# A change to a kernel

A Trainium2 kernel in raw Bass. Each change is traced through the code before it is run; then its result is given, and at the end why.

## The inputs

From the reference program:

~~~python
D_MODEL = 1024
BATCH = 1
SEQ = 256
DEPTH = 2
D_FF = 2816
DN_HEADS = 4
DN_HEAD_DIM = 128
DN_KEY_DIM = DN_HEADS * DN_HEAD_DIM
DN_VAL_DIM = DN_HEADS * DN_HEAD_DIM
DN_CONV = 4
DN_CHUNK = 64
CV_CHANNELS = 512
CV_KERNEL = 31
MLA_HEADS = 4
MLA_Q_LORA = 384
MLA_KV_LORA = 256
MLA_NOPE = 128
MLA_ROPE = 64
MLA_V = 128
ATTN_BLOCK = 128
ROPE_THETA = 10000.0
N_BRANCHES = 3
DEEPNORM_ALPHA = (2 * DEPTH) ** 0.25
DEEPNORM_BETA = (8 * DEPTH) ** -0.25
NORM_EPS = 1e-5
IN_SIZES = (DN_KEY_DIM, DN_KEY_DIM, DN_VAL_DIM, DN_VAL_DIM, DN_HEADS, DN_HEADS,
            2 * CV_CHANNELS, MLA_Q_LORA, MLA_KV_LORA, MLA_ROPE, N_BRANCHES * D_MODEL)
D_IN = sum(IN_SIZES)
DEPTH_2 = 1
D_MIX = D_MODEL
D_LRU = D_MIX // 2
D_ATTN = D_MIX - D_LRU
N_LRU_BLOCKS = 8
LRU_BLOCK = D_LRU // N_LRU_BLOCKS
CONV_WIDTH = 4
LRU_C = 8.0
N_HEADS = 8
HEAD_DIM = D_ATTN // N_HEADS
MOBA_BLOCK = 256
MOBA_TOPK = 3
Q_CHUNK = 32
REL_BUCKETS = 32
REL_MAX_DIST = 128
N_GROUPS = 4
EXPERTS_PER_GROUP = 8
def setup_inputs(seed=0):
    out = dict(first_inputs(seed))
    for name, value in second_inputs(seed + 1).items():
        if name != "x":
            out[name + "_2"] = value
    return out
def setup_inputs(seed=0):
    import zlib
    import numpy as np
    out = dict(_drawn_inputs(seed))
    spreads = {}
    factors = {'b_gate': 8.0,
     'dn_a_log': 3.704,
     'dn_norm_w': 27.286,
     'cv_glu_b': 8.0,
     'cv_dw_b': 8.0,
     'cv_ln_g': 8.0,
     'cv_ln_b': 8.0,
     'cv_b_pw2': 8.0,
     'mla_q_norm_w': 8.0,
     'mla_kv_norm_w': 8.0,
     'b_ada_2': 3.498,
     'conv_b_2': 6.182,
     'w_gate_a_2': 2.793,
     'b_gate_a_2': 55.992,
     'b_gate_x_2': 8.0,
     'norm_lru_g_2': 8.0,
     'norm_attn_g_2': 8.0,
     'ln1_b_2': 2.717,
     'b_router_group_2': 56.506,
     'b_router_expert_2': 54.953,
     'ln2_b_2': 2.76}
    for name, (base, spread) in spreads.items():
        noise = np.random.default_rng([zlib.crc32(name.encode()), seed]).standard_normal(out[name].shape)
        drawn = base * np.exp(spread * noise) if base else spread * noise
        out[name] = jnp.asarray(drawn.astype(out[name].dtype))
    for name, factor in factors.items():
        out[name] = (out[name] * factor).astype(out[name].dtype)
    return out
~~~

## The kernel

This version passes the check below. Parts that the changes do not touch are left out, as marked.

~~~python
from contextlib import ExitStack
import numpy as np
import concourse.bass as bass
from concourse import mybir
F32 = mybir.dt.float32
F32R = mybir.dt.float32r
I32 = mybir.dt.int32
ALU = mybir.AluOpType
ACT = mybir.ActivationFunctionType
AX = mybir.AxisListType.X
ds = bass.ds
P = 128
T = 256
NT = T // P
D = 1024
KD = D // P
DEPTH = 2
FF = 2816
NF = FF // P
# ... lines 20 to 24 left out
QL, KVL, NOPE, ROPE, VD = 384, 256, 128, 64, 128
# ... lines 26 to 32 left out
H2 = 8
# ... lines 34 to 38 left out
BUCKETS, MAX_DIST = 32, 128
PAD = CVK - 1
RAMP = 384
# ... lines 42 to 47 left out
C_ID, C_TRI, C_LEV, C_CAUSAL = 0, 128, 256, 256 + 128 * LEVELS
# ... lines 49 to 63 left out
def shape_constants():
# ... lines 65 to 75 left out
    rel = T - 1 - np.arange(RAMP)
# ... lines 77 to 83 left out
    half = ROPE // 2
# ... lines 85 to 101 left out
JOBS = (["gv0", "gv1", "gg0", "gg1", "q0", "q1", "k0", "k1", "v0", "v1", "z0", "z1", "ab",
# ... lines 103 to 106 left out
        + ["kk0", "kk1", "qk0", "qk1", "qrT", "s0", "s1", "s2", "s3"]
        + [f"{w}{t}.{lev}" for lev in range(LEVELS) for w in ("P", "MP", "MPT") for t in range(NT)]
# ... lines 109 to 120 stand in the diff
TWO_PI = (6.28125, 0.001934051513671875, float(2 * np.pi - 6.28125 - 0.001934051513671875))
class Steps:
    def __init__(self, eng, sem):
        self.eng, self.sem, self.n = eng, sem, 0
    def step(self, ins):
        ins.then_inc(self.sem, 1)
        self.n += 1
        return self.n
    def sync(self, n=None):
        if n is None:
            n = self.n
        if n > 0:
            self.eng.wait_ge(self.sem, n)
# ... lines 134 to 136 left out
def build(nc, A, out):
    ctx = ExitStack()
    with ctx:
        def sb(name, shape, dt=F32):
            return ctx.enter_context(nc.sbuf_tensor(name, shape, dt))
        names = {}
        def S(name):
            if name not in names:
                names[name] = ctx.enter_context(nc.semaphore(name))
            return names[name]
        cst = sb("cst", [P, C_ALL])
        ones = sb("ones", [P, P])
        h = sb("h", [P, NT, D])
        hT = sb("hT", [P, KD, T])
# ... lines 151 to 155 left out
        R2 = sb("R2", [P, 12 * T])
# ... lines 157 to 182 left out
        cond = sb("cond", [P, 8])
        silc = sb("silc", [P, 8])
# ... lines 185 to 189 left out
        rel = sb("rel", [BUCKETS + 1, H2])
# ... lines 191 to 205 left out
        ident = cst[:, C_ID:C_ID + P]
# ... lines 207 to 262 left out
        def take(eng, job):
            eng.wait_ge(bank_full[BANK[job]], ROUND[job] + 1)
        def bank(job):
            return ps[BANK[job]]
        def read(eng, job):
            eng.wait_ge(bank_free[BANK[job]], ROUND[job] + 1)
        def free(job):
            return bank_free[BANK[job]]
# ... lines 271 to 293 left out
        def split_high(act_, n, src):
# ... lines 295 to 299 left out
            nc.scalar.activation(dst, src, ACT.Copy).then_inc(high, 1)
# ... lines 301 to 316 left out
        def rsqrt(dve, st, y, v, tmp):
            st.sync()
            st.step(dve.tensor_scalar(y.bitcast(I32), v.bitcast(I32), -0.5, 1597463007.0, ALU.mult, ALU.add))
            for _ in range(3):
                st.sync()
                st.step(dve.tensor_tensor(tmp, y, y, ALU.mult))
                st.sync()
                st.step(dve.scalar_tensor_tensor(tmp, tmp, -0.5, v, ALU.mult, ALU.mult))
# ... lines 325 to 331 stand in the diff
        pflat = pcol[:, :, :].rearrange("p a b -> p (a b)")
        hflat = phalf[:, :, :].rearrange("p a b -> p (a b)")
        modc = pflat[:, 96:144]
        rbias = pflat[:, 160:196]
        lamc = pflat[:, 200:204]
        lam1 = pflat[:, 204:208]
# ... lines 338 to 343 stand in the diff
        yl, xc = cvu, cvg
        gate_a, gate_x = qnT, knT
# ... lines 346 to 351 left out
        diag = kdec
        g1row = kt[:, :, :, :].rearrange("p t h j -> p (t h j)")
        g2row = vt[:, :, :, :].rearrange("p t h j -> p (t h j)")
        q2T = kT[:, :, :, :].rearrange("p t h j -> p (t h j)").rearrange("p (c t) -> p c t", c=4)
        k2T = kbT[:, :, :, :].rearrange("p t h j -> p (t h j)").rearrange("p (c t) -> p c t", c=4)
        v2 = qT[:, :, :, :].rearrange("p t h j -> p t (h j)")
# ... lines 358 to 373 left out
        D2 = [R1[:, 0:2048], mA[:, 0:2048]]
        E_landed = [S(f"expert_unit_landed{s}") for s in range(2)]
# ... lines 376 to 384 stand in the diff
        for u, name in enumerate(UNITS2):
            landed2.append((landed2[u - 2] if u >= 2 else 0) + (32 if name == "router" else 16))
        def land2(eng, name, n=0):
            u = [k for k, x in enumerate(UNITS2) if x == name][n]
            eng.wait_ge(E_landed[u % 2], landed2[u])
            return E[u % 2]
# ... lines 391 to 396 stand in the diff
            source = {"x_lru": w_in2[:, :, 0:512], "y_lru": w_in2[:, :, 512:1024], "q": w_in2[:, :, 1024:1536],
                      "k": w_in2[:, :, 1536:2048], "v": w_in2[:, :, 2048:2560], "w_out0": w_out2[:, :, 0:512],
                      "w_out1": w_out2[:, :, 512:1024]}
            stored = False
            n_ada = 0
            for u, name in enumerate(UNITS2):
                s = u % 2
                if u >= 2:
                    sp.wait_ge(E_free[s], u // 2)
                if name == "router":
                    sp.dma_start(E[s][:, 0:KD * 4].rearrange("p (k n) -> p k n", k=KD),
                                 A["w_router_group_2"][0].rearrange("(k p) n -> p k n", p=P)).then_inc(E_landed[s], 16)
                    sp.dma_start(E[s][:, 32:32 + KD * 32].rearrange("p (k n) -> p k n", k=KD),
                                 A["w_router_expert_2"][0].rearrange("(k p) n -> p k n", p=P)).then_inc(E_landed[s], 16)
# ... lines 411 to 415 left out
                sp.dma_start(E[s][:, 0:4096].rearrange("p (k n) -> p k n", k=KD), src).then_inc(E_landed[s], 16)
            def expert(e, s, first):
                n = MOE_FIRST + (e * 6 if first else e * 6 - 12)
                if not first:
                    slot_wait2(sp, low, n + 5)
                for x, w in enumerate(("w1_2", "w3_2")):
                    sp.dma_start(E[s][:, x * 2048:(x + 1) * 2048].rearrange("p (k n) -> p k n", k=KD),
                                 A[w][0].rearrange("e (k p) n -> e p k n", p=P)[e]).then_inc(E_landed[s], 16)
                if not first:
                    slot_wait2(sp, low, n + 11)
                sp.dma_start(D2[s].rearrange("p (k n) -> p k n", k=2),
                             A["w2_2"][0].rearrange("e (k p) n -> e p k n", p=P)[e]).then_inc(D_landed[s], 16)
            for s in range(2):
                sp.wait_ge(E_free[s], len(UNITS2) // 2)
                if s == 0:
                    sp.wait_ge(S("w2_room"), 1)
# ... lines 432 to 435 left out
            sp.wait_ge(S("out_ready"), 2)
            sp.dma_start(out.rearrange("b (t p) d -> p (b t) d", p=P), h[:, :, :]).then_inc(S("out_stored"), 16)
            sp.wait_ge(S("out_stored"), 16)
        def slot_wait2(sp, sem, n):
            sp.wait_ge(sem, n)
            sp.sem_inc(S("sp_waited"), 1)
        def second_tensor(pe, mm, turn, owed, begin, end, wide_product, tall_product):
            meet(pe, "tensor", DEPTH, Steps(pe, S("pe_steps2")))
            def features(name, jobs, rhs):
                w = land2(pe, name)
                for n, job in enumerate(jobs):
                    b = begin(job)
                    for c in range(2):
                        for k in range(KD):
                            ins = mm(b[:, c * T:(c + 1) * T], w[:, k * 512 + (2 * n + c) * P:k * 512 + (2 * n + c + 1) * P],
                                     rhs[:, k, :], k == 0, k == KD - 1)
                    end(job, ins)
# ... lines 453 to 462 stand in the diff
                    b = begin(f"{prefix}{b4}")
                    for c in range(2):
                        for t in range(NT):
                            ins = turn(b[:, c * T + t * P:c * T + (t + 1) * P], xn[:, t, (2 * b4 + c) * P:(2 * b4 + c + 1) * P])
                    end(f"{prefix}{b4}", ins)
            def row_of(jobs, sem):
                for n, job in enumerate(jobs):
                    pe.wait_ge(sem, n + 1)
                    b = begin(job)
                    for c in range(4):
                        ins = mm(b[:, c * P:(c + 1) * P], ones[:, :], diag[:, c, :], True, True)
# ... lines 474 to 480 stand in the diff
                end(f"ramp{hd}", mm(b[:, 0:RAMP], ramp_tab[0:BUCKETS + 1, hd, :], cst[0:BUCKETS + 1, C_BUCKET:C_BUCKET + RAMP],
                                    True, True))
            for n in range(4):
                ada(n)
            turn_rows("u", S("xn2_ready"))
            for n in range(4):
# ... lines 487 to 506 stand in the diff
                for pr in range(2):
                    b = begin(f"{name}{pr}")
# ... lines 509 to 514 stand in the diff
                b = begin(f"a{hd}")
                half = slice(64 * (hd % 2), 64 * (hd % 2) + 64)
                for t in range(NT):
                    n = (t + 1) * P
                    ins = mm(b[:, t * P:t * P + n], q2T[half, hd // 2, t * P:(t + 1) * P], k2T[half, hd // 2, 0:n], True, True)
                end(f"a{hd}", ins)
            pe.wait_ge(S("sq_ready"), 1)
            b = begin("rms0")
# ... lines 523 to 528 stand in the diff
                for c in range(3):
                    ins = turn(b[:, c * P:(c + 1) * P], probs2[:, hd, c * P:(c + 1) * P])
# ... lines 531 to 542 stand in the diff
            ws = [land2(pe, f"w_out{n}") for n in range(2)]
            for t in range(NT):
                for n, w in enumerate(ws):
                    b = begin(f"wo{t}{n}")
                    for k in range(KD):
                        src = lru if k < 4 else attn
                        ins = mm(b[:, :], src[:, k % 4, t * P:(t + 1) * P], w[:, k * 512:(k + 1) * 512], k == 0, k == KD - 1)
                    end(f"wo{t}{n}", ins)
# ... lines 551 to 600 left out
        def value(pe, mm, begin, end, hd):
# ... lines 602 to 604 left out
            half = slice(64 * (hd % 2), 64 * (hd % 2) + 64)
# ... lines 606 to 612 left out
        def second_scalar(act_, st, copy):
# ... lines 614 to 616 left out
            sc.activation(pflat[:, 0:96], bank("rows2")[:, 0:96], ACT.Copy).then_inc(free("rows2"), 1)
# ... lines 618 to 622 left out
            for n in range(4):
# ... lines 624 to 631 left out
                ins.then_inc(free(f"u{n}"), 1)
            act_.wait_ge(S("ramp_stored"), 16 * H2)
            skew = bass.AP(ramp_dram.tensor, P - 1, [[RAMP - 1, P], [P * RAMP, H2], [1, T]])
            act_.dma_start(toep, skew).then_inc(S("toep_landed"), 16)
            act_.wait_ge(S("xl_zero"), 1)
            for n in range(2):
# ... lines 638 to 651 stand in the diff
                    for c in (2 * n, 2 * n + 1):
                        ins = sc.activation(dst[:, c, :], bank(f"{name}{n}")[:, (c % 2) * T:(c % 2 + 1) * T], ACT.Tanh,
                                            bias=hflat[:, at + c:at + c + 1], scale=0.5)
                        if c % 2 == 0:
                            st.step(ins)
                    ins.then_inc(free(f"{name}{n}"), 1)
# ... lines 658 to 663 left out
            sc.activation(spare, gate_a[:, :, :], ACT.Tanh).then_inc(S("tanh_log_a"), 1)
            act_.wait_ge(S("gelu_in"), 1)
# ... lines 666 to 684 stand in the diff
                take(act_, f"w{n}")
                for c in (2 * n, 2 * n + 1):
                    if c == 0:
                        act_.wait_ge(S("scale2"), 1)
                    ins = sc.activation(hT[:, c, :], bank(f"w{n}")[:, (c % 2) * T:(c % 2 + 1) * T], ACT.Identity,
                                        bias=modc[:, 24 + c:25 + c], scale=modc[:, 32 + c:33 + c])
                    if c % 2 == 0:
                        st.step(ins)
                ins.then_inc(free(f"w{n}"), 1)
            st.sync()
            read(act_, "w3")
            sc.activation(hh[:, :, :], hT[:, :, :], ACT.Copy).then_inc(hT_high, 1)
# ... lines 697 to 711 left out
            def tanh(e, s):
                for fc in range(2):
# ... lines 714 to 716 left out
                    sc.activation(moe_t[fc], ps[2 * s + fc][:, 0:T], ACT.Tanh, scale=0.5).then_inc(S("moe_tanh"), 1)
# ... lines 718 to 735 left out
        def second_vector(dve, st):
            def ada(n):
                u = ada_units[n]
                w = E[u % 2]
                dve.wait_ge(E_landed[u % 2], landed2[u])
                if n >= 4:
                    take(dve, f"ada{n - 4}")
                acc = ada_acc[n % 4]
                st.step(dve.tensor_scalar(acc, w[:, 0:512], silc[:, 0:1], None, ALU.mult))
                for k in range(1, KD):
                    st.sync()
                    ins = dve.scalar_tensor_tensor(acc, w[:, k * 512:(k + 1) * 512], silc[:, k:k + 1], acc, ALU.mult, ALU.add)
# ... lines 748 to 755 stand in the diff
            def rsq(y, v, tmp):
                rsqrt(dve, st, y, v, tmp)
            dve.wait_ge(S("rel_landed"), 16)
            dve.wait_ge(S("rel_mask"), 1)
            dve.tensor_copy(ramp_tab[0:BUCKETS + 1, :, :], rel[:, :].unsqueeze(2).broadcast_to([BUCKETS + 1, H2, P])
# ... lines 761 to 783 left out
            def ada_out(n):
                take(dve, f"ada{n}")
                dve.tensor_tensor(modc[:, 4 * n:4 * n + 4], bank(f"ada{n}")[:, 0:4], pflat[:, 8 + 4 * n:12 + 4 * n], ALU.add
                                  ).then_inc(free(f"ada{n}"), 1)
# ... lines 788 to 792 left out
                return dve.scalar_tensor_tensor(xc[:, c, :], src, w, xc[:, c, :], ALU.mult, ALU.add)
            for n in range(4):
# ... lines 795 to 802 stand in the diff
                for c in range(4):
                    if k:
                        st.sync(st.n - 3)
                    if (k, c) == (CONV - 1, 3):
# ... lines 807 to 828 stand in the diff
            dve.tensor_tensor(lam2, lam, lam1, ALU.min).then_inc(S("lam_abs"), 1)
            dve.wait_ge(S("lam_ln"), 1)
# ... lines 831 to 871 left out
            def rms(job, x, at):
                take(dve, job)
                dve.tensor_scalar(rms_v, bank(job)[:, 0:T], 1.0 / DL, EPS, ALU.mult, ALU.add).then_inc(free(job), 1)
                read(dve, job)
                rsq(rms_y, rms_v, rms_t)
# ... lines 877 to 882 stand in the diff
                b = bank(f"a{hd}")
                st.step(dve.scalar_tensor_tensor(probs2[:, hd, 0:P], b[:, 0:P], HD2 ** -0.5, toep[:, hd, P:T], ALU.mult, ALU.add))
                dve.scalar_tensor_tensor(probs2[:, hd, P:3 * P], b[:, P:3 * P], HD2 ** -0.5, toep[:, hd, :], ALU.mult, ALU.add
                                         ).then_inc(free(f"a{hd}"), 1)
                read(dve, f"a{hd}")
                st.step(dve.tensor_reduce(nmax2[:, hd, 0:1], probs2[:, hd, 0:P], AX, ALU.max))
# ... lines 889 to 895 stand in the diff
                st.sync()
# ... lines 897 to 909 stand in the diff
            for half in range(2):
                take(dve, "g2b0" if half else "g1b1")
                for c in range(4):
                    at = 40 + 4 * half + c
                    ins = dve.tensor_scalar(diag[:, c, :], ident, modc[:, at:at + 1], None, ALU.mult)
# ... lines 915 to 920 left out
            for t in range(NT):
                for n in range(2):
# ... lines 923 to 926 left out
                    dve.tensor_tensor(tmp, bank(job)[:, :], g1row[:, n * 512:(n + 1) * 512], ALU.mult).then_inc(free(job), 1)
# ... lines 928 to 940 left out
            dve.tensor_tensor(hl[:, :, :], hT[:, :, :], hh[:, :, :].bitcast(F32), ALU.subtract).then_inc(hT_split, 1)
# ... lines 942 to 949 left out
            dve.tensor_tensor(logit, bank("router")[:, 0:72].rearrange("p (t n) -> p t n", t=NT),
                              rbias.unsqueeze(1).broadcast_to([P, NT, 36]), ALU.add).then_inc(free("router"), 1)
# ... lines 952 to 1069 left out
        def affine(dve, st, tiles):
            for t in tiles:
                st.step(dve.tensor_tensor(h[:, t, :], h[:, t, :], gain2, ALU.mult))
                st.sync()
# ... lines 1074 to 1096 stand in the diff
            pool.memset(xlpad[:, :, 0:CONV - 1], 0.0).then_inc(S("xl_zero"), 1)
            st.sync()
            for n, name in enumerate(("w_gate_a_2", "w_gate_x_2")):
                for b in range(H2):
                    half = slice(64 * (b % 2), 64 * (b % 2) + 64)
                    pool.dma_start(wbd[half, 4 * n + b // 2, half], A[name][0, b]).then_inc(S("wbd_landed"), 16)
            pool.wait_ge(S("p2_ready"), H2)
            for dst, name in ((gain2, "ln1_g_2"), (bias2, "ln1_b_2")):
                pool.dma_start(dst, A[name].broadcast_to([P, D])).then_inc(S("gain2_landed"), 16)
            pool.wait_ge(S("gain2_landed"), 32)
            read(pool, "rows2")
            for at, n, name in ((0, GROUPS, "b_router_group_2"), (GROUPS, EXPERTS, "b_router_expert_2")):
                pool.dma_start(rbias[:, at:at + n], A[name].broadcast_to([P, n])).then_inc(S("rbias_landed"), 16)
            pool.wait_ge(S("gain_used"), 1)
            for dst, name in ((gain2, "ln2_g_2"), (bias2, "ln2_b_2")):
                pool.dma_start(dst, A[name].broadcast_to([P, D])).then_inc(S("gain2_landed"), 16)
        block = ctx.enter_context(nc.Block())
        @block.sync
        def _(sp):
            def slot_wait(sem, n):
                sp.wait_ge(sem, n)
                sp.sem_inc(S("sp_waited"), 1)
            sp.dma_start(cst[:, :], A["const"]).then_inc(S("const_landed"), 16)
            sp.dma_start(h[:, :, :], A["x"].rearrange("b (t p) d -> p (b t) d", p=P)).then_inc(S("x_landed"), 16)
            def ffn_weights(l, f):
                wg, wu, wd = A[f"ffn{f + 1}_w_gate"], A[f"ffn{f + 1}_w_up"], A[f"ffn{f + 1}_w_down"]
                base = l * LAYER_CHUNKS + f * (FFN_CHUNKS + GATE_CHUNKS)
                def pair(i, later):
                    for s in range(2):
# ... lines 1126 to 1133 left out
                        sp.dma_start(F[s][:, 2 * D:3 * D], wd[l, cols, :]).then_inc(F_d_landed[s], 16)
# ... lines 1135 to 1139 left out
            def unit(l, u, src, cols, at=0, wait=True):
# ... lines 1141 to 1144 left out
                sp.dma_start(W[s][:, at:at + k * cols].rearrange("p (k n) -> p k n", k=k), src).then_inc(W_landed[s], 16)
# ... lines 1146 to 1168 left out
        def _(pe):
            owed = []
            def mm(out_, lhsT, rhs, start, stop):
                ins = pe.matmul(out_, lhsT, rhs, start=start, stop=stop)
                if owed:
                    ins.then_inc(owed.pop(0), 1)
                return ins
            def turn(out_, in_, n=P):
                ins = pe.transpose(out_, in_, ident[0:n, 0:n])
                if owed:
                    ins.then_inc(owed.pop(0), 1)
                return ins
            def begin(job):
                if ROUND[job]:
                    pe.wait_ge(bank_free[BANK[job]], ROUND[job])
                return ps[BANK[job]]
            def end(job, ins):
                ins.then_inc(bank_full[BANK[job]], 1)
# ... lines 1187 to 1255 left out
            def features(l, u, jobs, width, K, rhs, offs):
                land(l, u)
                for n, job in enumerate(jobs):
                    b = begin(job)
                    for c in range(2):
                        off = offs[2 * n + c]
                        for k in range(K):
                            ins = mm(b[:, c * T:(c + 1) * T], W[u % 2][:, k * width + off:k * width + off + P],
                                     rhs[:, k, :], k == 0, k == K - 1)
                    end(job, ins)
# ... lines 1266 to 1292 left out
            with pe.Fori(0, DEPTH) as l:
# ... lines 1294 to 1378 left out
                for hd in range(HEADS):
                    b = begin(f"s{hd}")
                    half = slice(64 * (hd % 2), 64 * (hd % 2) + 64)
# ... lines 1382 to 1486 left out
        def _(act_):
            sc = nc.scalar
            st = Steps(act_, S("act_steps"))
            def ffn(l, f):
                base = l * LAYER_CHUNKS + f * (FFN_CHUNKS + GATE_CHUNKS)
                turn = l * NF + f * (NF // 2)
# ... lines 1493 to 1498 left out
                def tanh(c, s):
                    act_.wait_ge(S("gu_full"), c + (f * NF + 1))
                    sc.activation(th[s], ps[4 + s][:, 0:T], ACT.Tanh, scale=0.5).then_inc(S("ffn_tanh"), 1)
# ... lines 1502 to 1519 left out
            def high_banks(n):
                sc.activation(hh[:, 2 * n:2 * n + 2, :], hT[:, 2 * n:2 * n + 2, :], ACT.Copy).then_inc(hT_high, 1)
# ... lines 1522 to 1537 left out
                        high_banks(b)
            def copy(job, dst, scale=1.0, n=512):
                take(act_, job)
# ... lines 1541 to 1554 stand in the diff
            with act_.Fori(0, DEPTH) as l:
                meet(act_, "scalar", l, st)
                ffn(l, 0)
                act_.wait_ge(S("rows_full"), 1)
                sc.activation(pcol[:, :, :], ps[6][:, 0:384].rearrange("p (a n) -> p a n", a=3),
                              ACT.Copy).then_inc(S("cols_ready"), 1)
# ... lines 1561 to 1563 left out
                for n in range(2):
# ... lines 1565 to 1570 left out
                    ins.then_inc(free(f"gg{n}"), 1)
# ... lines 1572 to 1575 left out
                for t in range(NT):
                    take(act_, f"z{t}")
                    sc.activation(z[:, t, :, :].rearrange("p a b -> p (a b)"), bank(f"z{t}")[:, :], ACT.Tanh,
                                  scale=0.5).then_inc(S("z_tanh"), 1)
                for x in range(3):
                    act_.wait_ge(S("dn_tap"), 16 * (x + 1))
                    sc.activation(dnth[:, 4 * x:4 * x + 4, :], dn[:, 4 * x:4 * x + 4, :], ACT.Tanh,
                                  scale=0.5).then_inc(S("dn_tanh"), 1)
                read(act_, "ab")
                sc.activation(beta[:, :, :], abt[:, :, 4:8], ACT.Tanh, scale=0.5).then_inc(S("beta_tanh"), 1)
# ... lines 1586 to 1598 left out
                for job, chunks in (("cqTa", (0, 1)), ("cqTb", (2,))):
                    take(act_, job)
                    for c in chunks:
                        ins = sc.activation(cqT[:, c, :], bank(job)[:, (c % 2) * T:(c % 2 + 1) * T], ACT.Copy,
                                            scale=col("mla_q_norm_w", c))
                        if c == 0:
                            st.step(ins)
                    ins.then_inc(free(job), 1)
                take(act_, "ckvT")
                for c in range(2):
                    ins = sc.activation(ckvT[:, c, :], bank("ckvT")[:, c * T:(c + 1) * T], ACT.Copy,
                                        scale=col("mla_kv_norm_w", c))
                    if c == 0:
                        st.step(ins)
                ins.then_inc(free("ckvT"), 1)
# ... lines 1614 to 1627 left out
                for hd in range(HEADS):
                    act_.wait_ge(S("negmax"), 2 * hd + 2)
                    for t in range(NT):
                        cols = slice(0, P) if t == 0 else slice(P, 3 * P)
                        sc.activation(prob[hd][:, cols], prob[hd][:, cols], ACT.Exp, bias=nmax[:, hd, t:t + 1],
                                      scale=(NOPE + ROPE) ** -0.5, accum_out=psums[:, hd, t:t + 1]).then_inc(S("exp_s"), 1)
# ... lines 1634 to 1645 left out
                for n in range(2):
                    take(act_, f"oT{n}")
                    sc.activation(oT[:, 2 * n:2 * n + 2, :], bank(f"oT{n}")[:, :].rearrange("p (a b) -> p a b", a=2),
                                  ACT.Copy, scale=col("dn_norm_w", half=True)).then_inc(free(f"oT{n}"), 1)
                for n in range(2):
# ... lines 1651 to 1656 left out
                    ins.then_inc(free(f"cvb{n}"), 1)
                for n in range(2):
                    read(act_, f"cvb{n}")
                sc.activation(cvg[:, :, :], cvu[:, :, :], ACT.Tanh, scale=0.5).then_inc(S("cv_tanh"), 1)
# ... lines 1661 to 1665 left out
                def gate_out(i, s, more=True):
                    following = (i, 1) if s == 0 else (i + 1, 0)
                    for b in range(3):
# ... lines 1669 to 1682 left out
                        sc.activation(gth[s][b], ps[s * 3 + b][:, 0:T], ACT.Tanh,
                                      bias=phalf[:, tile, ds(i * 2 + (at + b * KD + s), 1)],
                                      scale=0.5).then_inc(S("gate_act"), 1)
# ... lines 1686 to 1691 left out
                gate_out(KD // 2 - 1, 1, more=False)
                columns(1, 2)
# ... lines 1694 to 1699 stand in the diff
            st = Steps(dve, S("dve_steps"))
            dve.sem_inc(low, 1)
# ... lines 1702 to 1793 left out
                return x.rearrange("p t h j -> p (t h) j")
            for b in (1, 3):
# ... lines 1796 to 1805 stand in the diff
            for t in range(NT):
                st.sync()
# ... lines 1808 to 1824 left out
            with dve.Fori(0, DEPTH) as l:
# ... lines 1826 to 1830 left out
                for n in range(2):
# ... lines 1832 to 1837 left out
                    ins.then_inc(free(f"gv{n}"), 1)
# ... lines 1839 to 1875 left out
                for t in range(NT):
                    dve.wait_ge(S("z_tanh"), t + 1)
                    zt = z[:, t, :, :].rearrange("p a b -> p (a b)")
                    dve.scalar_tensor_tensor(zt, zt, 1.0, bank(f"z{t}")[:, :], ALU.add, ALU.mult).then_inc(free(f"z{t}"), 1)
                take(dve, "ab")
                dve.tensor_copy(abt[:, :, :], bank("ab")[:, 0:16].rearrange("p (t n) -> p t n", t=NT)).then_inc(free("ab"), 1)
# ... lines 1882 to 1904 left out
                for t in range(NT):
                    for n, (job, dst, width, w) in enumerate(((f"cq{t}", cqn, QL, QL), (f"ck{t}", ckn, KVL + ROPE, KVL))):
                        take(dve, job)
                        dve.tensor_copy(dst[:, t, :], bank(job)[:, 0:width]).then_inc(free(job), 1)
# ... lines 1909 to 1940 left out
                dve.tensor_copy(Gs[:, :, :], bank("G")[:, 0:16].rearrange("p (t n) -> p t n", t=NT)).then_inc(free("G"), 1)
# ... lines 1942 to 1963 left out
                for t in range(NT):
# ... lines 1965 to 1970 left out
                    ins.then_inc(free(f"Gb{t}"), 1)
# ... lines 1972 to 1981 left out
                dve.sem_inc(free("qr"), 1)
                for w, dst in (("kk", AT), ("qk", QK)):
                    for t in range(NT):
                        take(dve, f"{w}{t}")
                        st.sync()
                        dve.tensor_tensor(dst[:, t, :, :].rearrange("p h j -> p (h j)"), bank(f"{w}{t}")[:, :],
                                          DT[:, t, :, :].rearrange("p h j -> p (h j)"), ALU.mult).then_inc(free(f"{w}{t}"), 1)
                for hd in range(HEADS):
                    take(dve, f"s{hd}")
                    dve.tensor_tensor(prob[hd], bank(f"s{hd}")[:, 0:3 * P], cst[:, C_CAUSAL:C_CAUSAL + 3 * P], ALU.add
                                      ).then_inc(free(f"s{hd}"), 1)
# ... lines 1993 to 2006 left out
                for lev in range(LEVELS):
                    for t in range(NT):
                        for w, X in (("MP", M), ("MPT", MT)):
# ... lines 2010 to 2012 left out
                            dve.tensor_tensor(x, x, bank(job)[:, :], ALU.subtract).then_inc(free(job), 1)
# ... lines 2014 to 2021 left out
                ins.then_inc(free("KS"), 1)
# ... lines 2023 to 2030 left out
                ins.then_inc(free("O1s"), 1)
# ... lines 2032 to 2052 left out
                for t in range(NT):
                    dve.tensor_scalar(cvn[:, t, :], bank(f"cvt{t}")[:, :], mvar[:, t, 0:1], ry[:, t:t + 1],
                                      ALU.subtract, ALU.mult).then_inc(free(f"cvt{t}"), 1)
# ... lines 2056 to 2094 left out
        def _(pool):
# ... lines 2096 to 2099 left out
            for c in range(8):
                pool.dma_start(cond[:, c:c + 1], A["c_2"].rearrange("b d -> d b")[c * P:(c + 1) * P, :]
                               ).then_inc(S("cond_landed"), 16)
            st.step(pool.memset(ones[:, :], 1.0))
            pool.memset(cvpad[:, :, 0:PAD], 0.0).then_inc(S("cvpad_zero"), 1)
            def load_gain(l, which):
                for dst, name in ((gain, f"ln{which}_g"), (bias, f"ln{which}_b")):
                    pool.dma_start(dst, A[name][ds(l, 1), :].broadcast_to([P, D])).then_inc(S("gain_landed"), 16)
# ... lines 2108 to 2121 left out
            with pool.Fori(0, DEPTH) as l:
# ... lines 2123 to 2133 left out
                for n, name in enumerate(("dn_a_log", "dn_dt_bias")):
                    pool.dma_start(dtab[:, 4 * n:4 * n + 4], A[name][ds(l, 1), :].broadcast_to([P, 4])).then_inc(S("dt_landed"), 16)
# ... lines 2136 to 2166 left out
def kernel(**inputs):
# ... lines 2168 to 2170 left out
    arrays, A = {}, {}
    for name in NAMES:
        a = np.ascontiguousarray(shape_constants() if name == "const" else inputs[name])
        arrays[f"in_{name}"] = a
        A[name] = nc.dram_tensor(f"in_{name}", a.shape, mybir.dt.from_np(a.dtype), kind="ExternalInput").ap()
# ... lines 2176 to 2178 left out
~~~

## The check

Each version is built for the chip and then run in the instruction-level simulator with its race detector on. The run must end, and the outputs must be finite and agree with the reference within bounds. A version can fail by a data race, a semaphore race, a deadlock, NaN or inf, wrong values, a read of memory that it has not written, or a refusal by the build. The simulator fills memory that was never written with NaN and refuses most reads of bytes that still belong to an earlier tile. The race detector takes semaphore waits and drains, with what follows from them, as order. Queue order serves between TensorE's matmuls and transposes, except in the row-tile case below; on another engine it does not order a compute instruction's write after an earlier compute instruction's read, whatever the distance. It also counts as data races, when nothing orders them, two engines on one PSUM bank and 32-partition quadrant, reads included; two matmuls from different row tiles of one tiling mode into one bank and quadrant; and two Pool instructions in which different Q7 cores both read or both write the same 16 partitions, the cores being counted from each operand's start partition. A wait on an engine's compute instruction covers its earlier compute instructions. Most reads of SBUF or PSUM bytes last written under another tensor's name are refused, padding included.

## Change 1, to the kernel above

~~~diff
--- before.py
+++ after.py
@@ -109,12 +109,11 @@
         + ["p0", "p1", "p2", "p3", "mo0", "mo1", "vn0", "S1", "KS", "vn1", "O0", "O1", "O1s", "oT0", "oT1"]
         + ["cvt0", "cvt1", "cvb0", "cvb1"])
 JOBS_2 = (["rows2"] + [f"ramp{n}" for n in range(H2)] + [f"ada{n}" for n in range(4)] + [f"u{n}" for n in range(4)]
-          + ["xl0", "xl1", "yl0", "yl1", "ada4", "ada5", "qq0", "qq1", "ada6", "kk20", "kk21", "ada7", "vv0", "vv1",
-             "g1b0", "g1b1", "ga0", "ga1", "gx0", "gx1"]
-          + [f"a{n}" for n in range(H2)] + ["rms0"]
-          + ["b0", "b1", "c0", "b2", "b3", "c1", "b4", "b5", "c2", "b6", "b7", "c3"]
-          + ["rms1", "ada8", "ada9", "ada10", "ada11", "wo00", "wo01", "wo10", "wo11", "g2b0", "g2b1"]
-          + [f"w{n}" for n in range(4)] + ["router"])
+          + ["xl0", "xl1", "yl0", "yl1", "ga0", "ga1", "gx0", "gx1", "qq0", "qq1", "kk20", "kk21", "vv0", "vv1"]
+          + [f"a{n}" for n in range(H2)] + ["rms0", "ada4", "row5"]
+          + ["b0", "b1", "c0", "b2", "b3", "c1", "row7", "b4", "b5", "c2", "b6", "b7", "c3"]
+          + ["ada5", "ada6", "ada7", "row9", "rms1", "row11", "g1b0", "g1b1", "ada8", "ada9", "ada10", "ada11"]
+          + ["wo00", "wo01", "wo10", "wo11", "g2b0", "g2b1"] + [f"w{n}" for n in range(4)] + ["router"])
 BANKS = 8
 BANK = {name: n % BANKS for jobs in (JOBS, JOBS_2) for n, name in enumerate(jobs)}
 ROUND = {name: n // BANKS for jobs in (JOBS, JOBS_2) for n, name in enumerate(jobs)}
@@ -325,7 +324,6 @@
                 st.sync()
                 st.step(dve.scalar_tensor_tensor(y, tmp, 1.5, y, ALU.add, ALU.mult))
             st.sync()
-        rows2 = R2[:, 1024:1152]
         ramp_tab = R2[:, 0:1024].rearrange("p (h n) -> p h n", h=H2)
         toep = R2[:, 0:2048].rearrange("p (h n) -> p h n", h=H2)
         yacc = R2[:, 0:2048].rearrange("p (t n) -> p t n", t=NT)
@@ -338,6 +336,7 @@
         lam2 = pflat[:, 208:212]
         cvflat = cvpad[:, :, :].rearrange("p a b -> p (a b)")
         ktflat = kt[:, :, :, :].rearrange("p t h j -> p (t h j)")
+        rows2 = ktflat[0:96, 2 * RAMP:2 * RAMP + P]
         stage = [mA[:, RAMP * n:RAMP * (n + 1)] for n in range(5)] + [ktflat[:, 0:RAMP], ktflat[:, RAMP:2 * RAMP], cvflat[:, 0:RAMP]]
         xlpad = R1[:, 0:4 * (T + CONV - 1)].rearrange("p (c t) -> p c t", c=4)
         ada_acc = [R1[:, 1036 + 512 * n:1036 + 512 * (n + 1)] for n in range(4)]
@@ -376,9 +375,8 @@
         E_free = [S(f"expert_unit_free{s}") for s in range(2)]
         D_landed = [S(f"expert_w2_landed{s}") for s in range(2)]
         ramp_dram = nc.dram_tensor("ramp", (H2, P, RAMP), F32, kind="Internal").ap()
-        ADA_FIRST = 4
-        UNITS2 = (["ada"] * 4 + ["x_lru", "y_lru", "ada", "ada", "q", "ada", "k", "ada", "v", "ada", "ada", "ada", "ada",
-                  "w_out0", "w_out1", "router"])
+        ADA_SUMS, ADA_ROWS = (0, 1, 2, 3, 4, 6, 8, 10), (5, 7, 9, 11)
+        UNITS2 = (["ada"] * 4 + ["x_lru", "y_lru", "q", "k", "v"] + ["ada"] * 8 + ["w_out0", "w_out1", "router"])
         ada_units = [u for u, name in enumerate(UNITS2) if name == "ada"]
         assert len(ada_units) == 12 and len(UNITS2) % 2 == 0
         landed2 = []
@@ -391,6 +389,21 @@
         def second_sync(sp):
             for s in range(2):
                 sp.wait_ge(W_free[s], DEPTH * UNITS_PER_SLOT + 1)
+            at = 0
+            for name, src in (("c", A["c_2"].rearrange("b (c p) -> (b c) p", p=P)),
+                              ("ada", A["b_ada_2"].rearrange("l (c p) -> (l c) p", p=P)),
+                              ("conv", A["conv_w_2"].rearrange("l k (c p) -> (l k c) p", p=P)),
+                              ("conv_b", A["conv_b_2"].rearrange("l (c p) -> (l c) p", p=P)),
+                              ("ba", A["b_gate_a_2"].rearrange("l (c two) n -> (l c) (two n)", two=2)),
+                              ("bx", A["b_gate_x_2"].rearrange("l (c two) n -> (l c) (two n)", two=2)),
+                              ("lam", A["lru_lambda_2"].rearrange("l (c p) -> (l c) p", p=P)),
+                              ("nl", A["norm_lru_g_2"].rearrange("l (c p) -> (l c) p", p=P)),
+                              ("na", A["norm_attn_g_2"].rearrange("l (c p) -> (l c) p", p=P))):
+                n = src.shape[0]
+                sp.dma_start(rows2[at:at + n, :], src).then_inc(S("rows2_landed"), 16)
+                at += n
+            assert at == 96
+            sp.dma_start(rel[0:BUCKETS, :], A["rel_bias_2"]).then_inc(S("rel_landed"), 16)
             w_ada = A["w_ada_2"][0].rearrange("(k p) n -> p k n", p=P)
             w_in2 = A["w_in_2"][0].rearrange("(k p) n -> p k n", p=P)
             w_out2 = A["w_out_2"][0].rearrange("(k p) n -> p k n", p=P)
@@ -453,10 +466,22 @@
                 owed.append(E_free[UNITS2.index(name) % 2])
             def ada(n):
                 b = begin(f"ada{n}")
-                pe.wait_ge(S("ada_acc"), n + 1)
+                if n in ADA_ROWS:
+                    read(pe, f"row{n}")
+                    rows = slice(0, 1)
+                else:
+                    pe.wait_ge(S("ada_acc"), ADA_SUMS.index(n) + 1)
+                    rows = slice(0, P)
                 for c in range(4):
-                    ins = mm(b[:, c:c + 1], ada_acc[n % 4][:, c * P:(c + 1) * P], ones[:, 0:1], True, True)
+                    ins = mm(b[:, c:c + 1], ada_acc[n % 4][rows, c * P:(c + 1) * P], ones[rows, 0:1], True, True)
                 end(f"ada{n}", ins)
+            def ada_row(n):
+                w = land2(pe, "ada", n)
+                b = begin(f"row{n}")
+                for k in range(KD):
+                    ins = mm(b[0:1, :], silc[:, k:k + 1], w[:, k * 512:(k + 1) * 512], k == 0, k == KD - 1)
+                end(f"row{n}", ins)
+                owed.append(E_free[ada_units[n] % 2])
             def turn_rows(prefix, sem):
                 pe.wait_ge(sem, 2)
                 for b4 in range(4):
@@ -474,7 +499,7 @@
                     end(job, ins)
             pe.wait_ge(S("rows2_landed"), 16 * 9)
             b = begin("rows2")
-            end("rows2", turn(b[:, 0:P], rows2))
+            end("rows2", turn(b[:, 0:96], rows2, 96))
             pe.wait_ge(S("ramp_tab"), 1)
             for hd in range(H2):
                 b = begin(f"ramp{hd}")
@@ -487,20 +512,6 @@
                 read(pe, f"u{n}")
             features("x_lru", ("xl0", "xl1"), hT)
             features("y_lru", ("yl0", "yl1"), hT)
-            ada(4)
-            ada(5)
-            features("q", ("qq0", "qq1"), hT)
-            ada(6)
-            features("k", ("kk20", "kk21"), hT)
-            ada(7)
-            w = land2(pe, "v")
-            for t in range(NT):
-                b = begin(f"vv{t}")
-                for k in range(KD):
-                    ins = mm(b[:, :], hT[:, k, t * P:(t + 1) * P], w[:, k * 512:(k + 1) * 512], k == 0, k == KD - 1)
-                end(f"vv{t}", ins)
-            owed.append(E_free[UNITS2.index("v") % 2])
-            row_of(("g1b0", "g1b1"), S("diag1"))
             pe.wait_ge(S("wbd_landed"), 32 * H2)
             pe.wait_ge(S("xc_ready"), 1)
             for n, name in enumerate(("ga", "gx")):
@@ -509,6 +520,15 @@
                     for c in range(2):
                         ins = mm(b[:, c * T:(c + 1) * T], wbd[:, n * 4 + 2 * pr + c, :], xc[:, 2 * pr + c, :], True, True)
                     end(f"{name}{pr}", ins)
+            features("q", ("qq0", "qq1"), hT)
+            features("k", ("kk20", "kk21"), hT)
+            w = land2(pe, "v")
+            for t in range(NT):
+                b = begin(f"vv{t}")
+                for k in range(KD):
+                    ins = mm(b[:, :], hT[:, k, t * P:(t + 1) * P], w[:, k * 512:(k + 1) * 512], k == 0, k == KD - 1)
+                end(f"vv{t}", ins)
+            owed.append(E_free[UNITS2.index("v") % 2])
             for job in ("qq0", "qq1", "kk20", "kk21", "vv0", "vv1"):
                 read(pe, job)
             for hd in range(H2):
@@ -523,6 +543,8 @@
             for c in range(4):
                 ins = mm(b[:, 0:T], ones[:, :], lsq[:, c, :], c == 0, c == 3)
             end("rms0", ins)
+            ada(4)
+            ada_row(5)
             for hd in range(H2):
                 pe.wait_ge(S("p2_ready"), hd + 1)
                 b = begin(f"b{hd}")
@@ -531,12 +553,19 @@
                 end(f"b{hd}", ins)
                 if hd >= 1:
                     value(pe, mm, begin, end, hd - 1)
+                if hd == 3:
+                    ada_row(7)
             value(pe, mm, begin, end, H2 - 1)
+            for n in (5, 6, 7):
+                ada(n)
+            ada_row(9)
             pe.wait_ge(S("sq_ready"), 2)
             b = begin("rms1")
             for c in range(4):
                 ins = mm(b[:, 0:T], ones[:, :], lsq[:, c, :], c == 0, c == 3)
             end("rms1", ins)
+            ada_row(11)
+            row_of(("g1b0", "g1b1"), S("diag1"))
             for n in range(8, 12):
                 ada(n)
             pe.wait_ge(S("merged2"), 8)
@@ -638,14 +667,6 @@
                 copy(f"xl{n}", xlpad[:, 2 * n:2 * n + 2, CONV - 1:])
             for n in range(2):
                 copy(f"yl{n}", yl[:, 2 * n:2 * n + 2, :])
-            for n in range(2):
-                copy(f"qq{n}", q2T[:, 2 * n:2 * n + 2, :])
-            for n in range(2):
-                copy(f"kk2{n}", k2T[:, 2 * n:2 * n + 2, :])
-            for t in range(NT):
-                copy(f"vv{t}", v2[:, t, :])
-            for n in range(2):
-                copy(f"g1b{n}", g1row[:, n * 512:(n + 1) * 512])
             for x, (name, dst, at) in enumerate((("ga", gate_a, 76), ("gx", gate_x, 80))):
                 for n in range(2):
                     take(act_, f"{name}{n}")
@@ -666,19 +687,34 @@
             sc.activation(gelu_t, gelu_t, ACT.Tanh, scale=0.7978845608028654).then_inc(S("gelu_tanh"), 1)
             act_.wait_ge(S("mult2"), 1)
             sc.activation(spare, spare, ACT.Sqrt).then_inc(S("mult_ready"), 1)
+            for n in range(2):
+                copy(f"qq{n}", q2T[:, 2 * n:2 * n + 2, :])
+            for n in range(2):
+                copy(f"kk2{n}", k2T[:, 2 * n:2 * n + 2, :])
+            for t in range(NT):
+                copy(f"vv{t}", v2[:, t, :])
             for hd in range(H2):
                 act_.wait_ge(S("negmax2"), hd + 1)
                 for t in range(NT):
                     cols = slice(0, P) if t == 0 else slice(P, 3 * P)
                     sc.activation(probs2[:, hd, cols], probs2[:, hd, cols], ACT.Exp, bias=nmax2[:, hd, t:t + 1],
                                   accum_out=sums2[:, hd, t:t + 1]).then_inc(S("exp2"), 1)
+            def copy_row(n):
+                copy(f"row{n}", ada_acc[n % 4][0:1, :])
+            copy_row(5)
             for hd in range(H2):
                 if hd >= 4:
                     take(act_, f"c{(hd - 4) // 2}")
                 copy(f"b{hd}", PT2[:, hd % 4, :], n=3 * P)
+                if hd == 4:
+                    copy_row(7)
                 if hd % 2 and hd >= 3:
                     copy(f"c{hd // 2 - 1}", attn[:, hd // 2 - 1, :], n=T)
             copy("c3", attn[:, 3, :], n=T)
+            copy_row(9)
+            copy_row(11)
+            for n in range(2):
+                copy(f"g1b{n}", g1row[:, n * 512:(n + 1) * 512])
             for n in range(2):
                 copy(f"g2b{n}", g2row[:, n * 512:(n + 1) * 512])
             for n in range(4):
@@ -748,8 +784,13 @@
                     if k < KD - 1:
                         st.step(ins)
                 ins.then_inc(S("ada_acc"), 1)
-                dve.wait_ge(S("ada_acc"), n + 1)
+                dve.wait_ge(S("ada_acc"), ADA_SUMS.index(n) + 1)
                 dve.sem_inc(E_free[u % 2], 1)
+            dve.wait_ge(S("sil_tanh"), 1)
+            st.step(dve.tensor_scalar(cond[:, :], cond[:, :], 0.5, None, ALU.mult))
+            st.sync()
+            st.step(dve.scalar_tensor_tensor(silc[:, :], silc[:, :], 1.0, cond[:, :], ALU.add, ALU.mult))
+            st.sync()
             for n in range(4):
                 ada(n)
             meet(dve, "vector", DEPTH, st)
@@ -795,8 +836,6 @@
                 ada_out(n)
             read(dve, "ada3")
             dve.tensor_scalar(modc[:, 8:16], modc[:, 8:16], 1.0, None, ALU.add).then_inc(S("scale1"), 1)
-            ada(4)
-            ada(5)
             read(dve, "xl0")
             read(dve, "xl1")
             for k in range(CONV):
@@ -807,22 +846,6 @@
                         conv_tap(k, c).then_inc(S("xc_ready"), 1)
                     else:
                         st.step(conv_tap(k, c))
-            ada_out(4)
-            ada_out(5)
-            read(dve, "ada5")
-            ada(6)
-            ada(7)
-            ada_out(6)
-            ada_out(7)
-            for half in range(2):
-                if half:
-                    take(dve, "g1b0")
-                for c in range(4):
-                    at = 16 + 4 * half + c
-                    ins = dve.tensor_scalar(diag[:, c, :], ident, modc[:, at:at + 1], None, ALU.mult)
-                    if c < 3:
-                        st.step(ins)
-                ins.then_inc(S("diag1"), 1)
             lam = pflat[:, 84:88]
             st.step(dve.tensor_scalar(lam1, lam, -1.0, None, ALU.mult))
             st.sync()
@@ -877,6 +900,7 @@
                 for c in range(4):
                     dve.scalar_tensor_tensor(x[:, c, :], x[:, c, :], pflat[:, at + c:at + c + 1], rms_y, ALU.mult, ALU.mult
                                              ).then_inc(S("merged2"), 1)
+            ada(4)
             dve.wait_ge(S("toep_landed"), 16)
             for hd in range(H2):
                 take(dve, f"a{hd}")
@@ -889,7 +913,9 @@
                 st.step(dve.tensor_reduce(nmax2[:, hd, 1:2], probs2[:, hd, P:3 * P], AX, ALU.max))
                 st.sync()
                 dve.tensor_scalar(nmax2[:, hd, :], nmax2[:, hd, :], -1.0, None, ALU.mult).then_inc(S("negmax2"), 1)
+            ada(6)
             rms("rms0", lru, 88)
+            ada_out(4)
             for hd in range(H2):
                 dve.wait_ge(S("exp2"), 2 * hd + 2)
                 st.step(dve.reciprocal(sums2[:, hd, :], sums2[:, hd, :]))
@@ -897,13 +923,24 @@
                 st.step(dve.tensor_scalar(probs2[:, hd, 0:P], probs2[:, hd, 0:P], sums2[:, hd, 0:1], None, ALU.mult))
                 dve.tensor_scalar(probs2[:, hd, P:3 * P], probs2[:, hd, P:3 * P], sums2[:, hd, 1:2], None, ALU.mult
                                   ).then_inc(S("p2_ready"), 1)
+            ada(8)
             for c in range(4):
                 read(dve, f"c{c}")
             dve.tensor_tensor(lsq[:, :, :], attn, attn, ALU.mult).then_inc(S("sq_ready"), 1)
-            for n in range(8, 12):
-                ada(n)
+            ada(10)
             rms("rms1", attn, 92)
-            for n in range(8, 12):
+            ada_out(5)
+            read(dve, "ada5")
+            for half in range(2):
+                if half:
+                    take(dve, "g1b0")
+                for c in range(4):
+                    at = 16 + 4 * half + c
+                    ins = dve.tensor_scalar(diag[:, c, :], ident, modc[:, at:at + 1], None, ALU.mult)
+                    if c < 3:
+                        st.step(ins)
+                ins.then_inc(S("diag1"), 1)
+            for n in range(6, 12):
                 ada_out(n)
             read(dve, "ada11")
             dve.tensor_scalar(modc[:, 32:40], modc[:, 32:40], 1.0, None, ALU.add).then_inc(S("scale2"), 1)
@@ -1074,23 +1111,6 @@
                 st.step(dve.tensor_tensor(h[:, t, :], h[:, t, :], bias2, ALU.add))
         def second_pool(pool, st):
             meet(pool, "gpsimd", DEPTH, st)
-            st.step(pool.memset(rows2, 0.0))
-            st.sync()
-            at = 0
-            for name, src in (("c", A["c_2"].rearrange("b (c p) -> (b c) p", p=P)),
-                              ("ada", A["b_ada_2"].rearrange("l (c p) -> (l c) p", p=P)),
-                              ("conv", A["conv_w_2"].rearrange("l k (c p) -> (l k c) p", p=P)),
-                              ("conv_b", A["conv_b_2"].rearrange("l (c p) -> (l c) p", p=P)),
-                              ("ba", A["b_gate_a_2"].rearrange("l (c two) n -> (l c) (two n)", two=2)),
-                              ("bx", A["b_gate_x_2"].rearrange("l (c two) n -> (l c) (two n)", two=2)),
-                              ("lam", A["lru_lambda_2"].rearrange("l (c p) -> (l c) p", p=P)),
-                              ("nl", A["norm_lru_g_2"].rearrange("l (c p) -> (l c) p", p=P)),
-                              ("na", A["norm_attn_g_2"].rearrange("l (c p) -> (l c) p", p=P))):
-                n = src.shape[0]
-                pool.dma_start(rows2[at:at + n, :], src).then_inc(S("rows2_landed"), 16)
-                at += n
-            assert at == 96
-            pool.dma_start(rel[0:BUCKETS, :], A["rel_bias_2"]).then_inc(S("rel_landed"), 16)
             pool.memset(rel[BUCKETS:BUCKETS + 1, :], MASKED).then_inc(S("rel_mask"), 1)
             pool.wait_ge(S("rel_mask"), 1)
             st.step(pool.memset(wbd, 0.0))
@@ -1541,14 +1561,12 @@
                 src = bank(job)[:, 0:n]
                 if len(dst.shape) == 3:
                     src = src.rearrange("p (a b) -> p a b", a=dst.shape[1])
-                sc.activation(dst, src, ACT.Copy, scale=scale).then_inc(free(job), 1)
+                sc.activation(dst, src[0:dst.shape[0]], ACT.Copy, scale=scale).then_inc(free(job), 1)
             for b in (0, 2):
                 act_.wait_ge(S("x_turned"), b + 1)
                 st.step(sc.activation(hT[:, 2 * b:2 * b + 2, :].rearrange("p a b -> p (a b)"), ps[4 + b][:, :], ACT.Copy))
                 st.sync()
                 high_banks(b)
-            act_.wait_ge(S("cond_landed"), 16 * 8)
-            sc.activation(silc[:, :], cond[:, :], ACT.Tanh, scale=0.5).then_inc(S("sil_tanh"), 1)
             act_.wait_ge(S("angle_ready"), 2)
             st.step(sc.activation(cos[:, :, :], cos[:, :, :], ACT.Sin))
             st.step(sc.activation(sin[:, :, :], sin[:, :, :], ACT.Sin))
@@ -1694,6 +1712,8 @@
                 ffn(l, 1)
                 columns(2, 3)
                 act_.wait_ge(hT_high, l * 6 + 8)
+            act_.wait_ge(S("cond_landed"), 16 * 8)
+            sc.activation(silc[:, :], cond[:, :], ACT.Tanh, scale=0.5).then_inc(S("sil_tanh"), 1)
             second_scalar(act_, st, copy)
         @block.vector
         def _(dve):
@@ -1796,10 +1816,6 @@
                 dve.wait_ge(S("x_turned"), b + 1)
                 st.step(dve.tensor_copy(hT[:, 2 * b:2 * b + 2, :].rearrange("p a b -> p (a b)"), ps[4 + b][:, :]))
             low_banks(0)
-            dve.wait_ge(S("sil_tanh"), 1)
-            st.step(dve.tensor_scalar(cond[:, :], cond[:, :], 0.5, None, ALU.mult))
-            st.sync()
-            st.step(dve.scalar_tensor_tensor(silc[:, :], silc[:, :], 1.0, cond[:, :], ALU.add, ALU.mult))
             dve.wait_ge(S("pos_landed"), 16 * NT)
             dve.wait_ge(S("const_landed"), 16)
             st.step(dve.tensor_copy(mvar[:, :, 0], pos[:, :]))
~~~

### Trace

1. Hunks in order.
 - JOBS_2 is reordered, with new jobs row5/7/9/11.
 - rows2 moves from R2 to `ktflat[0:96, 768:896]`.
 - UNITS2 is reordered and split into ADA_SUMS and ADA_ROWS.
 - SP takes over the nine rows2 DMAs and the rel DMA.
 - PE: `ada` gains a one-partition form, `ada_row` is new, the rows2 transpose is 96 wide, the gates move before q/k/v, and the g1b broadcast moves late.
 - ACT: q/k/v copies move after the gates, `copy_row` is added, g1b copies move late.
 - DVE: silu moves to the start of `second_vector`; ada sums, `ada_out` and diag1 move.
 - Pool loses the memset and the DMAs.
 - `copy` slices its source; the silu tanh moves after the ACT loop.

2. Job numbering. rows2=0, ramp 1–8, ada0–3 9–12, u 13–16, xl/yl 17–20, ga/gx 21–24, qq 25–26, kk2 27–28, vv 29–30, a 31–38, rms0 39, ada4 40, row5 41, b0 42, b1 43, c0 44, b2 45, b3 46, c1 47, row7 48, b4 49, b5 50, c2 51, b6 52, b7 53, c3 54, ada5–7 55–57, row9 58, rms1 59, row11 60, g1b 61–62, ada8–11 63–66, wo 67–70. Does PE begin jobs in this order? `value(hd-1)` after b1 opens c0 and after b3 opens c1; `if hd == 3: ada_row(7)` follows, then b4. The tail is ada 5,6,7, row9, rms1, row11, g1b, ada8–11. The order agrees.

3. Can a `begin` wait for ever? Job i needs job i−8 freed. row5 (41) needs a2, which DVE frees in the softmax loop. c1 (47) needs rms0, and row7 (48) needs ada4; DVE frees both before its p2 loop. b4 (49) needs row5, copied by ACT before its b loop. b6 (52) needs c0, copied at hd=3. ada6 (56) needs row7, copied at hd=4. ada8 (63) needs ada5, freed by `ada_out(5)` before diag1. ada9 (64) needs ada6, freed after the diag loop, whose `take g1b0` is met because g1b0 is earlier on PE. No cycle appears.

4. Unit slots. Units: ada0–3 at 0–3, x_lru 4, y_lru 5, q 6, k 7, v 8, ada4–11 at 9–16, w_out0 17, w_out1 18, router 19: length 20, twelve ada, so the assert holds. DVE sums 4,6,8,10 are units 9,11,13,15, all slot 1; PE rows are 10,12,14,16, all slot 0.
 - Unit 9 needs E_free[1]≥4: units 1,3,5,7, the last paid by v's first matmul.
 - Unit 10 needs E_free[0]≥5: v's debt, paid by the first a0 matmul.
 - Unit 11 needs 5, paid by DVE in `ada(4)`.
 - Unit 12 needs 6, paid at b0; unit 14 needs 7, paid at b4; unit 16 needs 8, paid at rms1.
 - Unit 18 needs 9, paid at g1b0; unit 17 needs E_free[1]≥8, paid by `ada(10)`.
 Each increment precedes the next load of its slot, so no wait can be met by a wrong increment.

5. Does DVE's position block this? `ada(6)` waits for unit 11, hence for SP to pass unit 10, hence for a0. a0 waits for the ACT copies, which follow mult_ready; the moved `ada(4)` stands after the rms definition, past the printed recurrence start. Lines 831–871 are left out, but mult2 belongs to that chain and sq_ready 1 gates rms0. `ada(8)` takes ada4, issued before b0. `ada(10)` takes ada6, issued after value(7), needing count `index(6)+1 = 6`; counts 5,6,7,8 go to ada 4,6,8,10. Nothing loops back.

6. Accumulator reuse. row5 and row9 use ada_acc[1], row7 and row11 ada_acc[3]; sums use 0 and 2. `copy_row(9)` overwrites ada_acc[1], which the ada5 matmuls read. Is that ordered? row9 is issued after ada5 on PE, and the copy takes row9's bank_full; a wait covers earlier instructions. The same holds for row5 after ada1, row7 after ada3, and row11 after ada7. `ada(8)` rewrites acc 0 after taking ada4; `ada(10)` takes ada6. PE reads rows only after `read(pe, f"row{n}")`. Whether another view of R1 lives in columns 1548–3084 during attention rests on lines left out.

7. Row arithmetic and legality. `mm(b[0:1, :], silc[:, k:k + 1], w[...512])` has K=128, M=1, N=512, one bank of 2 KiB, with start at k=0 only. The Trainium skill's tensor page gives `lhsT.T @ rhs`, so the row is silc times the weights, the value the DVE sums would give after the partition sum. Then K=1, M=128, N=1 against `ones[0:1,0:1]` places element c*128+p on partition p, matching the old layout. All K=1 operands start at partition 0, so one row tile. The row matmul sets written bits for quadrant 0 only, and later users start with their own clear. ACT reads only partition 0 through `src[0:dst.shape[0]]`; full-height copies are unchanged.

8. rows2: row counts are 8+48+16+4+4+4+4+4+4 = 96, so all 96 partitions are written; nine DMAs give 144, the value PE waits for. `turn(..., rows2, 96)` gives [128,96], and ACT reads 0:96. The bytes are written and read under kt; stages use ktflat columns 0–767, so 768–895 is apart. g1row overwrites kt much later, after g1b.

9. Does the SP write of kt race with layer 1's reads of kt? It is no longer behind `meet`. The printed wait is W_free on both slots; the order of the final W units is left out. SP, however, also loads the last `ffn_weights` chunks through counted slot waits, and those chunks are freed in the second feed-forward, after the mixer's output has gone into h. With 22 chunks and two slots this appears to place SP well after the DeltaNet reads, although lines 1126–1168 hide the exact call order. This is the main residual doubt.

10. silu: ACT writes silc after its loop, before second_scalar; cond_landed is complete. DVE waits for sil_tanh before altering cond, and syncs before `ada(0)`. PE's silc reads follow ada_acc waits, hence the silc write. ACT does not depend on DVE's ada here, so the meet is reached. rel has its own buffer: SP writes partitions 0–31 and Pool 32, and DVE waits for both semaphores.

11. Modulation: diag1 needs modc 16–23 from ada4 and ada5, and `read(dve, "ada5")` covers both. ada 6–11 fill 24–47 before `read(dve, "ada11")` and scale2. The removed DVE block before `lam` carried no wait needed for xc, since the gate matmuls wait for xc_ready and DVE later follows their result.

12. Forecast: the riskiest new access is the early SP write of rows2 into kt; `sp.wait_ge(W_free[s], DEPTH * UNITS_PER_SLOT + 1)` together with SP's earlier chunk waits closes it as far as printed. Next is an unseen R1 alias. No certain fault was found, and a pass is the likelier result.

Verdict before the run: it passes the check (chance of passing: 73 in 100).

### Result

The version passed the check.

## Why change 1 passed

A near version deadlocked:

~~~text
DeadlockException: Deadlock detected!
simulate(): machine quiescent with 39 timeline(s) still parked — deadlock:
  core 0 I-2730: parked on SemWait { wait: SyncWait { sync_type: semaphore, id: 108, ant_name: Some("bank_free0"), wait_mode: sem_ge_imm, wait_value: Some(6), wait_reg: None }, receive_overhead_ns: 29 }
  core 0 I-429: parked on SemWait { wait: SyncWait { sync_type: semaphore, id: 188, ant_name: Some("expert_unit_free0"), wait_mode: sem_ge_imm, wait_value: Some(7), wait_reg: None }, receive_overhead_ns: 0 }
[cut]
~~~

From that version to this one:

~~~diff
--- before.py
+++ after.py
@@ -916,4 +916,5 @@
             ada(6)
             rms("rms0", lru, 88)
+            ada_out(4)
             for hd in range(H2):
                 dve.wait_ge(S("exp2"), 2 * hd + 2)
@@ -929,5 +930,4 @@
             ada(10)
             rms("rms1", attn, 92)
-            ada_out(4)
             ada_out(5)
             read(dve, "ada5")
~~~

The tightest place is bank 0. `ada4` is job 40 and `row7` is job 48, so PE's `begin("row7")` waits for `bank_free0` to reach 6, which comes only when `ada_out(4)` frees `ada4`. In this version `ada_out(4)` stands right after `rms("rms0", lru, 88)`, before the p2 loop. It needs only PE's `ada(4)`, issued before `b0`, so DVE frees the bank without needing anything that follows `row7`.

The near version put `ada_out(4)` after `rms("rms1", attn, 92)`, behind DVE's `read(dve, f"c{c}")`. PE reaches `row7` after `value(2)`, while `c1` is still open, so DVE could never pass the read of `c1`: PE waited for DVE, and DVE for PE.

The message fits. The wait on `bank_free0` for 6 is likely PE's at `row7`. The wait on `expert_unit_free0` for 7 is likely SP's for unit 14, whose seventh free is the debt `row7` would have left. The cut message does not name the engines.

The rule comes from the code: `begin` waits for `ROUND[job]` frees, with banks dealt modulo 8.

The trace in hindsight. The forecast was right. Step 3 decided it: `row7` (48) needs `ada4`, freed by DVE before its p2 loop; the near run shows exactly that edge. Recounted, job numbers 0 to 70, the slot counts 4 to 9, the 96 rows and the kt columns 768 to 895 agree with the code. Step 12 ranked the rows2 write first, while the near run points to the bank order of step 3. Steps 5, 6 and 9 leaned on left-out lines: the recurrence, R1's other views and SP's final weight loads. The pass settles those doubts for the simulator's checks only; a chip run was not run.

To carry over. When jobs share banks in a fixed rotation and work is moved, check for each inserted job that the job eight places earlier is freed by a consumer that does not first wait for anything issued after the inserted job.
